# A change to a kernel

A Trainium2 kernel in raw Bass. Each change is traced through the code before it is run; then its result is given, and at the end why.

## The inputs

From the reference program:

~~~python
D_MODEL = 2048
BATCH = 1
SEQ = 512
DEPTH = 1
GRID_W = 64
ROPE_THETA = 10000.0
RMS_EPS = 1e-6
Q_BLOCK = 128
N_HEADS_A = 8
N_KV_A = 2
HEAD_DIM_A = 128
GROUPS_A = N_HEADS_A // N_KV_A
N_HEADS_B = 8
Q_LORA = 512
KV_LORA = 512
NOPE_DIM_B = 128
ROPE_DIM_B = 64
V_DIM_B = 128
QK_DIM_B = NOPE_DIM_B + ROPE_DIM_B
D_FF = ((8 * D_MODEL // 3 + 255) // 256) * 256
PLE_DIM = 256
COL_SIZES = (
    N_HEADS_A * HEAD_DIM_A,
    N_KV_A * HEAD_DIM_A,
    N_KV_A * HEAD_DIM_A,
    Q_LORA,
    KV_LORA,
    ROPE_DIM_B,
    D_MODEL,
    D_MODEL,
)
IN_COLS = sum(COL_SIZES)
SPLITS = tuple(int(s) for s in np.cumsum(COL_SIZES)[:-1])
kernel_name = "hybrid_gqa_mla_gated_encoder_block"
_drawn_inputs = setup_inputs
def setup_inputs(seed: int = 0) -> dict:
    key = jax.random.key(seed)
    ks = jax.random.split(key, 32)
    f32 = jnp.float32
    def w(k, shape, fan_in):
        return jax.random.normal(k, shape, f32) * (fan_in ** -0.5)
    def gain(k, n):
        return 1.0 + 0.02 * jax.random.normal(k, (DEPTH, n), f32)
    return {
        "x": jax.random.normal(ks[0], (BATCH, SEQ, D_MODEL), f32),
        "p": jax.random.normal(ks[1], (DEPTH, BATCH, SEQ, PLE_DIM), f32),
        "g_mix": gain(ks[2], D_MODEL),
        "w_in": w(ks[3], (DEPTH, D_MODEL, IN_COLS), D_MODEL),
        "q_norm_a": gain(ks[4], HEAD_DIM_A),
        "k_norm_a": gain(ks[5], HEAD_DIM_A),
        "q_a_norm": gain(ks[6], Q_LORA),
        "w_q_b": w(ks[7], (DEPTH, Q_LORA, N_HEADS_B * QK_DIM_B), Q_LORA),
        "kv_a_norm": gain(ks[8], KV_LORA),
        "w_kv_b": w(ks[9], (DEPTH, KV_LORA, N_HEADS_B * (NOPE_DIM_B + V_DIM_B)), KV_LORA),
        "w_a_out": w(ks[10], (DEPTH, N_HEADS_A * HEAD_DIM_A, D_MODEL), N_HEADS_A * HEAD_DIM_A),
        "w_b_out": w(ks[11], (DEPTH, N_HEADS_B * V_DIM_B, D_MODEL), N_HEADS_B * V_DIM_B),
        "w_o": w(ks[12], (DEPTH, D_MODEL, D_MODEL), D_MODEL),
        "g_ffn": gain(ks[13], D_MODEL),
        "w_gate_up": w(ks[14], (DEPTH, D_MODEL, 2 * D_FF), D_MODEL),
        "w_down": w(ks[15], (DEPTH, D_FF, D_MODEL), D_FF),
        "g_ple": gain(ks[16], D_MODEL),
        "w_ple_gate": w(ks[17], (DEPTH, D_MODEL, D_MODEL), D_MODEL),
        "w_ple_proj": w(ks[18], (DEPTH, PLE_DIM, D_MODEL), PLE_DIM),
        "g_ple_post": gain(ks[19], D_MODEL),
        "g_final": 1.0 + 0.02 * jax.random.normal(ks[20], (D_MODEL,), f32),
    }
def setup_inputs(seed=0):
    import zlib
    import numpy as np
    out = dict(_drawn_inputs(seed))
    spreads = {}
    factors = {'g_mix': 8.0,
     'q_norm_a': 8.0,
     'k_norm_a': 8.0,
     'q_a_norm': 8.0,
     'kv_a_norm': 8.0,
     'g_ffn': 4.1,
     'g_ple': 64.0,
     'g_ple_post': 55.248,
     'g_final': 8.263}
    for name, (base, spread) in spreads.items():
        noise = np.random.default_rng([zlib.crc32(name.encode()), seed]).standard_normal(out[name].shape)
        drawn = base * np.exp(spread * noise) if base else spread * noise
        out[name] = __import__('jax').numpy.asarray(drawn.astype(out[name].dtype))
    for name, factor in factors.items():
        out[name] = (out[name] * factor).astype(out[name].dtype)
    return out
~~~

## The kernel

This version passes the check below. Parts that the changes do not touch are left out, as marked.

~~~python
from contextlib import ExitStack
import numpy as np
import concourse.bass as bass
from concourse import mybir
F32 = mybir.dt.float32
F32R = mybir.dt.float32r
ALU = mybir.AluOpType
ACT = mybir.ActivationFunctionType
AX_X = mybir.AxisListType.X
P = 128
SEQ = 512
D = 2048
# ... lines 13 to 20 left out
FF = D_FF // P
# ... lines 22 to 27 left out
RAW = 4
# ... lines 29 to 37 left out
N_MERGE = N_B + 32
N_WO = N_MERGE + 16
# ... lines 40 to 47 left out
G_WO = G_MERGE + 8
G_E = G_WO + 8
G_PLE = G_E + 8
G_END = G_PLE + 8
UNITS = FF + 24
LAST_UNIT = UNITS - 1
A11, A21, A22, A12 = range(4)
B11_, T1_, T4_, B21_, T2_, B22_, T3_ = range(7)
ALPHA, BETA, DELTA, GAMMA = range(4)
BANK_OF = (ALPHA, GAMMA, DELTA, BETA, ALPHA, GAMMA, ALPHA)
def pairs(v):
    return 6 if v >= FF + 16 else 8
def generation(v):
    return 0 if v < FF else 1 + (v - FF) // 8
def first_unit(g):
    return 0 if g == 0 else FF + 8 * (g - 1)
# ... lines 64 to 70 stand in the diff
GAINS = 90
OP_Q, OP_KR, OP_B = 4, 12, 13
OPS_B = 4
def build(nc, xT, pT, gains, tables, mats, w_in, w_qb, w_kvb, w_a, w_b, w_o, w_gu, w_dn, w_dn6, w_pg, w_pp,
          outT):
    with ExitStack() as ctx:
        def sb(name, shape, dt=F32):
            return ctx.enter_context(nc.sbuf_tensor(name, shape, dt))
        def sem(name):
            return ctx.enter_context(nc.semaphore(name))
        raw = sb("raw", [P, RAW, COLS // P, KP, P])
        w_hi = sb("w_hi", [P, HL, COLS // P, KP, P], F32R)
        w_lo = sb("w_lo", [P, HL, COLS // P, KP, P], F32R)
        res = sb("res", [P, KD, SEQ])
        with nc.sbuf_tensor("tmp", [P, 4, SEQ], F32) as tmp:
# ... lines 86 to 88 left out
        with nc.sbuf_tensor("tab", [P, 4, SEQ], F32) as tab:
# ... lines 90 to 92 left out
        with nc.sbuf_tensor("rstd", [P, 3, SEQ], F32) as rstd:
# ... lines 94 to 97 left out
        gn = sb("gn", [P, GAINS])
# ... lines 99 to 103 left out
        with nc.sbuf_tensor("sum_r", [P, 2, SEQ], F32R) as sum_r:
            pass
        raw_6 = sb("raw_6", [P, 8 * P])
        with nc.sbuf_tensor("arena", [P, 32, 2, SEQ], F32R) as arena:
            pass
        r0, r3, r1, r2 = (arena[:, 8 * i:8 * i + 8] for i in range(4))
        emb = sb("emb", [P, KD, SEQ])
        sb("between", [P, 20, 2, SEQ])
        x_last = sb("x_last", [P, 2, SEQ])
# ... lines 113 to 115 left out
        ps = ctx.enter_context(nc.psum_tensor("ps", [P, 8, SEQ], F32))
# ... lines 117 to 120 left out
        raw_in = [sem(f"raw_in{i}") for i in range(RAW)]
        w_hi_done, w_lo_done, piece_used = sem("w_hi_done"), sem("w_lo_done"), sem("piece_used")
        emptied = sem("emptied")
# ... lines 124 to 146 left out
        mrg_sum, mrg_hi, mrg_lo = sem("mrg_sum"), sem("mrg_hi"), sem("mrg_lo")
        s_in = [sem(f"s_in{i}") for i in range(8)]
        sum_1_in = [sem(f"sum_1_in{i}") for i in range(2)]
        s_hi, s_lo, s_used, s_sum = sem("s_hi"), sem("s_lo"), sem("s_used"), sem("s_sum")
# ... lines 151 to 156 stand in the diff
        fill_hi, fill_lo, added = sem("fill_hi"), sem("fill_lo"), sem("added")
        emb_group, emb_normed = sem("emb_group"), sem("emb_normed")
        tail_tile, tail_emptied, tail_mul, tail_res = (sem("tail_tile"), sem("tail_emptied"), sem("tail_mul"),
# ... lines 160 to 165 left out
        def u_tile(k):
            return (r0 if k < 8 else r1)[:, k % 8]
# ... lines 168 to 176 left out
        def n_tile(k):
            return arena[:, N_AT[k]]
# ... lines 179 to 195 left out
        LAST_HI, LAST_LO = ([arena[:, i] for i in of] for of in ((8, 9, 10, 12), (13, 14, 16, 30)))
# ... lines 197 to 203 left out
        S_HI = [flat(w_hi[:, 0]), flat(w_hi[:, 1]), hi_2[:]]
        S_LO = [flat(w_lo[:, 0]), flat(w_lo[:, 1]), lo_2[:]]
        E_HI, E_LO = ([of[i] for i in (2, 1, 0, 1)] for of in (S_HI, S_LO))
        def as_4_by_256(slot):
            return slot.rearrange("p (t k c) -> p t k c", t=2, k=KP)
        def columns(v):
            return slice(0, pairs(v) * P)
        def ring(n):
            return (1, 0, 2)[n % 3]
        def operand(v, j):
            i = (A11, A21, A22, A12, A21, A12, A22)[j]
            return RAWS[raw_slot(v, i)][:, columns(v)]
        def x_slot(g, j):
            s, n = (7 * g + j) % 8, 6 if g == 3 else 8
            a = arena[:, 4 * s:4 * s + 4].rearrange("p u t c -> p (u t c)")
            return a[:, 0:n * 512].rearrange("p (t k c) -> p t k c", t=2, k=n)
        X_HALF = [slice(0, 256), slice(256, 512)]
        def hid_row(u, i):
# ... lines 222 to 230 stand in the diff
            first = 7 * (first_unit(g) - 1)
            at = {first: [(0, 0)], first + 1: [(0, 1)]}
            for j in range(1, 7):
# ... lines 234 to 237 left out
        for g in (1, 2, 3):
            for at, parts in fills(g).items():
                FILLS[at] = [(g, j, h) for j, h in parts]
# ... lines 241 to 245 left out
        def _(sp):
            def load(n, j, w, k0, col, cols=COLS):
                at = col * KP if isinstance(col, int) else sp.snap(col * KP)
                src = w[k0 // KP * P:(k0 // KP + 1) * P, bass.ds(at, cols * KP)]
                if not isinstance(n, int) or n >= RAW:
                    sp.wait_ge(w_lo_done, n - RAW + 1)
# ... lines 252 to 290 left out
            def gated_a_store(i, s):
                sp.wait_ge(emptied, G_MERGE if isinstance(i, int) and i == 7 else i * 3 + G_B + 5)
# ... lines 293 to 351 left out
            with sp.Fori(1, 8) as g:
                col = sp.snap(g * COLS)
                for j in range(4):
                    load(g * 4 + N_WO + j, j, w_o, 4 * j, col)
            def block_rows(v, i):
                if v < FF:
                    return w_gu[(4 * v + i) * P:(4 * v + i + 1) * P, :]
                if v < FF + 16:
                    at = (4 * (v - FF) + i) * P
                    return w_dn[at:at + P, :]
# ... lines 362 to 374 stand in the diff
                    sp.wait_ge(s_sum, 3 * (v - 2) + 1)
                elif i == A21:
                    sp.wait_ge(s_sum, 3 * (v - 2) + 3)
                elif i == A12:
                    sp.wait_ge(s_lo, 7 * (v - 2) + 6)
                else:
                    sp.wait_ge(s_lo, 7 * (v - 2) + 7)
                slot = raw_slot(v, i)
                sp.dma_start(RAWS[slot][:, columns(v)], block_rows(v, i)).then_inc(s_in[slot], 16)
# ... lines 384 to 388 left out
            def fill(g, j):
                sp.wait_ge(hid_out, 16 * min(8 * g, FF // 2))
                if j:
                    sp.wait_ge(s_used, 7 * (first_unit(g) - 1) + j)
                elif g == 1:
                    sp.wait_ge(xs_lo, 22)
                else:
                    sp.wait_ge(s_used, 7 * first_unit(g - 1))
                n = 6 if g == 3 else 8
                sp.dma_start(x_slot(g, j)[:, 1].bitcast(F32),
                             hid[g - 1, HID_BLOCK[j], :, 0:n, :]).then_inc(fill_in[j], 16)
            def residual_again(i):
                sp.wait_ge(h_out, 16 * 8)
                sp.dma_start(res[:, 4 * i:4 * i + 4, :],
                             h_dram[4 * i:4 * i + 4].rearrange("k p s -> p k s")).then_inc(h_in[i], 16)
            for v in range(UNITS):
# ... lines 405 to 422 stand in the diff
                    residual_again(3)
                if last_before:
                    fill(last_before, 3)
                if v == FF + 1:
                    sp.wait_ge(hid_out, 16 * (FF // 2 - 1))
                    residual_again(0)
                block_load(v, A21)
                block_load(v, A22)
                if last_before:
                    for j in range(4, 7):
                        fill(last_before, j)
                if v == FF + 2:
                    sp.wait_ge(hidden, FF)
                    residual_again(2)
                if v == FF + 1:
                    sp.wait_ge(hidden, FF - 1)
                    residual_again(1)
                if v >= 4 and v % 2 == 0 and v // 2 - 2 < FF // 2:
                    hidden_store(v // 2 - 2)
                for g in (1, 2, 3):
                    if v == first_unit(g) - 1:
                        fill(g, 0)
                if v == LAST_UNIT - 5:
                    sp.wait_ge(s_used, 7 * (FF + 16))
# ... lines 447 to 453 stand in the diff
                for j in range(4):
                    load(g * 4 + N_PLE + j, j, w_pg, 4 * j, col)
            o_v = outT.rearrange("p (h k s) -> p h k s", h=2, k=KD)
# ... lines 457 to 462 left out
        def _(pe):
            mm = nc.tensor.matmul
            def product(out, hi, lo, x, start, stop, more=False):
# ... lines 466 to 471 stand in the diff
                for k, x in enumerate(xs):
                    if before:
                        before(k)
                    for t in range(tiles):
                        i = product(ps[:, bank + t, :], w_hi[:, s, t, k], w_lo[:, s, t, k],
                                    x, first and k == 0, last and k == len(xs) - 1)
                i.then_inc(piece_used, 1)
            def free(g, lag=2):
                if not isinstance(g, int) or g >= lag:
                    pe.wait_ge(emptied, g - lag + 1)
            def total(norm, bank):
                if norm == 1:
                    pe.wait_ge(acc_done, SQUARES[norm])
                    mm(ps[:, bank, :], ones, sums(norm), start=True, stop=True).then_inc(tot_done, 1)
# ... lines 486 to 490 left out
                mm(ps[:, bank, :], ones_r[:], SUM_PARTS[norm][:, 1, :], start=False, stop=True).then_inc(tot_done, 1)
            def head_total(m):
                pe.wait_ge(hsq_lo, m + 1)
                mm(ps[:, 7, :], ones_r[:], SQ_PARTS[:, 0, :], start=True, stop=False)
                mm(ps[:, 7, :], ones_r[:], SQ_PARTS[:, 1, :], start=False, stop=True).then_inc(htot, 1)
# ... lines 496 to 499 left out
            def score(n, q_ops, k_ops, need, need_more=None):
# ... lines 501 to 503 left out
                pe.wait_ge(op_lo, need)
# ... lines 505 to 552 left out
            def rotary_key_group():
                free(2)
                for j in range(4):
                    pe.wait_ge(w_lo_done, N_KR + j + 1)
# ... lines 557 to 612 left out
            def mla_q(h, odd):
                pe.wait_ge(emptied, h * 3 + G_B - 1)
# ... lines 615 to 622 left out
            pe.wait_ge(emptied, G_LAT + 4)
            for j in range(2):
                piece(N_LAST_GATES + 4 + j, j, 0, u_pieces(2 + j), j == 0, False)
            pe.wait_ge(emptied, G_LAT + 5)
# ... lines 627 to 634 left out
            pe.wait_ge(emptied, G_B + 1)
# ... lines 636 to 639 left out
            def mla_head(pair, odd):
# ... lines 641 to 648 left out
                pe.wait_ge(emptied, h * 3 + G_B + 3)
# ... lines 650 to 654 left out
                pe.wait_ge(emptied, h * 3 + G_B + 4)
# ... lines 656 to 673 left out
            pe.wait_ge(emptied, G_B + 23)
# ... lines 675 to 679 left out
            pe.wait_ge(emptied, G_MERGE)
# ... lines 681 to 692 left out
            def w_o_group(g, n, s, pieces):
                free(g)
                for j in pieces:
                    pe.wait_ge(mrg_lo, 2 * j + 2)
                    piece(n + j, j, 2 * (1 - s), [m_tile(4 * j + k) for k in range(4)], j == 0, j == 3)
            with pe.Fori(0, 3) as i:
                for s in range(2):
                    w_o_group(i * 2 + G_WO + s, i * 8 + N_WO + 4 * s, s, range(4))
            w_o_group(G_WO + 6, N_WO + 24, 0, range(4))
            w_o_group(G_WO + 7, N_WO + 28, 1, range(3))
            pe.wait_ge(w_lo_done, N_WO + 32)
            hi, lo = as_4_by_256(S_HI[2]), as_4_by_256(S_LO[2])
            for k in range(4):
                for t in range(2):
                    i = product(ps[:, t, :], hi[:, t, k], lo[:, t, k], m_tile(12 + k), False, k == 3)
            i.then_inc(piece_used, 1)
            def n_group(g, n, pair):
                free(g, 4)
                for j in range(4):
                    piece(n + j, j, 2 * pair, [n_tile(4 * j + k) for k in range(4)], j == 0, j == 3)
            def down(g, n, pair0, need):
                pe.wait_ge(ff_lo, need)
                for d in range(8):
                    free(g + d, 4)
                    piece(n + d, d, 2 * ((pair0 + d) % 4), [r1[:, k] for k in range(4)], True, True)
            def strassen(v, j):
                n, w = 7 * v + j, v - FF
                if j == 0 and v == 1:
                    pe.wait_ge(emptied, G_E)
                elif j == 0 and v >= 2:
                    if w < 2:
                        pe.wait_ge(ff_sum, 2 * v - 2)
# ... lines 725 to 728 left out
                if j >= 4:
                    if v < FF:
                        pe.wait_ge(snap, 3 * v + j - 3)
                    else:
                        pe.wait_ge(added, 5 * w + j - 3)
                g = generation(v)
                if v == 0:
                    pe.wait_ge(xs_lo, (7, 8, 14, 14, 15, 16, 17)[j])
# ... lines 737 to 749 stand in the diff
                for j in range(7):
                    strassen(v, j)
                    if v == 0 and j == 5:
                        pe.wait_ge(emptied, G_E)
# ... lines 754 to 756 left out
            for g in range(8):
                if g == 2:
                    pe.wait_ge(added, 5 * 24)
                if g >= 4:
                    free(G_E + g, 4)
                pe.wait_ge(w_lo_done, N_E + g // 2 + 1)
                hi, lo = (of[g // 2].rearrange("p (k c) -> p k c", k=2) for of in (E_HI, E_LO))
# ... lines 764 to 769 left out
            def n_group(g, n, pair):
                free(g, 4)
                for j in range(4):
                    piece(n + j, j, 2 * pair, [n_tile(4 * j + k) for k in range(4)], j == 0, j == 3)
# ... lines 774 to 777 left out
            pe.wait_ge(emptied, G_PLE)
# ... lines 779 to 786 left out
            def last_tile(th, t, step=None):
                for j in range(4):
                    if step and j == 3:
                        step()
                    if th == 0 and t == 0:
                        pe.wait_ge(w_lo_done, LAST + j + 1)
                    hi, lo = as_piece(LAST_HI[j]), as_piece(LAST_LO[j])
# ... lines 794 to 798 left out
            def half_total(th):
                pe.wait_ge(emptied, G_PLE + 6 + th)
# ... lines 801 to 806 left out
                mm(out, ones, tab[:, 1, HALF[th]], start=False, stop=True).then_inc(tot_done, 1)
# ... lines 808 to 815 left out
        def _(act):
            def copy(out, in_, scale=1.0):
                return nc.scalar.activation(out, in_, ACT.Copy, scale=scale)
            def whi(n, j):
                count = (n - j) * 4 + 16
                act.wait_ge(raw_in[j], count)
                if isinstance(n, int) and n >= LAST:
                    act.wait_ge(piece_used, N_E + 4)
                    copy(as_piece(LAST_HI[j]), raw[:, j]).then_inc(w_hi_done, 1)
                    return
                if isinstance(n, int) and n == N_WO + 31:
                    act.wait_ge(mrg_sum, 8)
                    copy(S_HI[2], flat(raw[:, j])).then_inc(w_hi_done, 1)
                    return
                if isinstance(n, int) and N_E <= n < N_E + 3:
                    act.wait_ge(s_used, 7 * LAST_UNIT + 5 + n - N_E)
                    copy(E_HI[n - N_E], flat(raw[:, j])).then_inc(w_hi_done, 1)
# ... lines 833 to 835 left out
                copy(w_hi[:, j % HL], raw[:, j]).then_inc(w_hi_done, 1)
            def square(s, tile, sq, need, count):
                act.wait_ge(need, count)
# ... lines 839 to 841 left out
            def sum_split(norm):
                act.wait_ge(acc_done, SQUARES[norm])
                copy(SUM_PARTS[norm][:, 0, :], sums(norm)).then_inc(sum_hi, 1)
            def root(turn, bank, dst, width, t=slice(0, SEQ)):
# ... lines 846 to 849 left out
                nc.scalar.activation(rstd[:, dst, t], rstd[:, dst, t], ACT.Exp, scale=-0.5).then_inc(root_done, 1)
            sq_a = tmp[:, 2:4, :]
            sq_b = tab[:, 0:2, :]
            def head_square(m, tile, need, count):
                act.wait_ge(need, count)
                nc.scalar.activation(res[:, 13:14, :], tile, ACT.Square).then_inc(hsq, 1)
                act.wait_ge(hsq, m + 1)
                copy(SQ_PARTS[:, 0:1, :], res[:, 13:14, :]).then_inc(hsq_hi, 1)
# ... lines 858 to 1021 left out
            def mla_q_split(h, need):
                act.wait_ge(emptied, need)
                act.wait_ge(scores, h * 4 + 4 * HEADS)
                op_split(Q_B, res[:, 0, :], SB)
            def mla_pe_split(pair, odd):
                act.wait_ge(roped, pair + 12)
                for rows in (LOWER, UPPER):
                    op_split(PE_B[rows], res[UPPER if odd else LOWER, 6, :], SB)
            def mla_k_split(n, bank=0):
                act.wait_ge(piece_used, n + 1)
                copy(K_B[:, 0, :], ps[:, bank, :]).then_inc(k_hi, 1)
            def mla_v_copy(bank=1):
                copy(res[:, 3, :], ps[:, bank, :]).then_inc(v_copied, 1)
# ... lines 1035 to 1086 left out
            for p in range(8):
# ... lines 1088 to 1092 left out
                copy((r1 if p < 4 else r2)[:, 2 * p % 8:2 * p % 8 + 2, 0, :], tmp[:, 0:2, :]).then_inc(mrg_hi, 1)
            def hi(v, j):
# ... lines 1095 to 1097 left out
                elif j < 4:
                    act.wait_ge(s_in[raw_slot(v, (A11, None, A22, A12)[j])], raw_count(v))
                else:
                    act.wait_ge(s_sum, 3 * v + {4: 1, 5: 2, 6: 3}[j])
                if n < 3:
                    act.wait_ge(piece_used, N_WO + 30 + n)
                else:
                    act.wait_ge(s_used, n - 2)
                copy(S_HI[ring(n)][:, columns(v)], operand(v, j)).then_inc(s_hi, 1)
                for part in FILLS.get(n, []):
                    fill_split(*part)
            def fill_split(g, j, h):
                act.wait_ge(fill_in[j], 16 * g)
                x = fill_part(g, j, h)
                copy(x[:, 0], x[:, 1].bitcast(F32)).then_inc(fill_hi, 1)
            def x_split(j, out_k, in_, made=0, used=0):
# ... lines 1114 to 1117 left out
                copy(x_slot(0, j)[:, 0, out_k], in_).then_inc(xs_hi, 1)
            def h_store(g):
                act.wait_ge(emptied, G_WO + g + 1)
                act.dma_start(h_dram[2 * g:2 * g + 2].rearrange("k p s -> p k s"),
                              res[:, 2 * g:2 * g + 2, :]).then_inc(h_out, 16)
            def x_tiles(g):
                act.wait_ge(h_out, 16 * g + 16)
                for k in (2 * g, 2 * g + 1):
                    act.wait_ge(sq_done, 24 + k + 1)
                    copy(res[:, k, :], res[:, k, :], gn[:, G_FFN + k:G_FFN + k + 1]).then_inc(x_made, 1)
            LEFT, RIGHT = X_HALF
            SIX, TWO = slice(0, 6), slice(6, 8)
            def snap_s1(u):
                act.wait_ge(s_used, 7 * u + 1)
# ... lines 1132 to 1151 stand in the diff
                    act.wait_ge(s_used, 7 * LAST_UNIT + (1 if k < 11 else 2 if k < 14 else 3))
                copy(n_tile(k)[:, 0, :], res[:, k, :], gn[:, G_PLEN + k:G_PLEN + k + 1]).then_inc(u_hi, 1)
            ln_exp_table()
            for g in range(8):
                b, e = N_WO + 4 * g, g - 1
# ... lines 1157 to 1161 left out
                if g:
                    act.wait_ge(x_made, 2 * g)
# ... lines 1164 to 1166 left out
                else:
                    hi(0, 0)
                if 1 <= g <= 4:
                    x_split(T1_, two, res[:, 2 * e:2 * e + 2, LEFT], e + 1)
                if g < 7:
                    whi(b + 5, 1)
                if g >= 5:
                    x_split(T4_, two, res[:, 2 * e:2 * e + 2, LEFT], 3 * e - 5)
                if g == 7:
                    x_split(T2_, SIX, res[:, 0:6, LEFT], 12, N_WO + 29)
# ... lines 1177 to 1185 stand in the diff
                    hi(0, 3)
                for k in (2 * g, 2 * g + 1):
                    square(24 + k, res[:, k, :], sq_b, emptied, G_WO + g + 1)
            hi(0, 4)
            snap_s1(0)
            x_split(T2_, TWO, res[:, 6:8, LEFT], 15)
            hi(0, 5)
            snap_row(0)
            x_split(B22_, TWO, x_last[:, :, RIGHT])
            sum_split(3)
            x_split(T3_, TWO, res[:, 6:8, RIGHT], 16)
            hi(0, 6)
            for v in range(1, UNITS):
                for j in range(7):
                    hi(v, j)
                    if j == 0 and v <= FF:
                        snap_s2(v - 1)
                    if v == 1 and j == 0:
# ... lines 1204 to 1210 stand in the diff
                    if j == 5 and v < FF:
                        snap_row(v)
                    if v == FF + 18 and j in (2, 4):
                        act.wait_ge(p_in, 16)
                        copy(P_T[j // 2 - 1][:, 0, :], P_IN[:, j // 2 - 1, :]).then_inc(u_hi, 1)
                    if v in range(FF + 19, FF + 23) and j in (2, 4):
                        final_tile(2 * (v - FF - 19) + j // 2 - 1)
            def squares(first, count):
                for i in range(first, first + count):
                    k = i % 16
                    tile, need, count = ((res[:, k, :], added, 5 * (16 + k // 2) + 5) if i < 16 else
                                         (emb[:, k, :], emptied, G_E + k // 2 + 1))
                    square(40 + i, tile, sq_b, need, count)
            act.wait_ge(s_lo, 7 * UNITS)
# ... lines 1225 to 1241 left out
            def after_gate(g):
                for k in (2 * g, 2 * g + 1):
                    square(72 + k, res[:, k, :], sq_b, pg_res, g + 1)
                for k in (2 * g, 2 * g + 1):
                    copy(emb[:, k, :], res[:, k, :], gn[:, G_FIN + k:G_FIN + k + 1]).then_inc(gained, 1)
            for g in range(8):
                b = N_PLE + 4 * g
                def gate_here(i):
                    act.wait_ge(emptied, G_PLE + i + 1)
# ... lines 1251 to 1298 left out
            for th in range(2):
# ... lines 1300 to 1304 left out
                for k in (14, 15):
                    copy(emb[:, k, HALF[th]], res[:, k, HALF[th]], gn[:, G_FIN + k:G_FIN + k + 1]).then_inc(gained, 1)
# ... lines 1307 to 1310 left out
        def _(dve):
# ... lines 1312 to 1352 left out
            def recip(turn, norm, bank, r, width, t=slice(0, SEQ)):
                refined(rstd[:, r, t], sums(norm)[:, t], ps[:, bank, t], width, log_done, root_done, turn, refine,
                        rstd_done)
                dve.wait_ge(rstd_done, turn + 1)
# ... lines 1357 to 1653 left out
            def add_residual(d, pair, n):
                dve.wait_ge(piece_used, n + 1)
                r = res[:, 2 * d:2 * d + 2, :]
                tt(r, ps[:, 2 * pair:2 * pair + 2, :], r, ALU.add).then_inc(emptied, 1)
            def lo(v, j):
# ... lines 1659 to 1661 left out
                tt(S_LO[s][:, columns(v)], operand(v, j), S_HI[s][:, columns(v)], ALU.subtract).then_inc(s_lo, 1)
# ... lines 1663 to 1670 left out
            def sum_2(v):
                dve.wait_ge(s_lo, 7 * v + 2)
                out = a_raw(v, A21)
                tt(out, out, a_raw(v, A11), ALU.subtract).then_inc(s_sum, 1)
            def sum_4(v):
                dve.wait_ge(s_lo, 7 * v + 4)
                dve.wait_ge(s_sum, 3 * v + 1)
                tt(a_raw(v, A12), a_raw(v, A12), a_raw(v, A21), ALU.subtract).then_inc(s_sum, 1)
            def sum_3(v):
                tt(a_raw(v, A22), a_raw(v, A22), a_raw(v, A21), ALU.subtract).then_inc(s_sum, 1)
            def x_low(e, j, out_k, in_):
                dve.wait_ge(xs_hi, e + 1)
                x = x_slot(0, j)
                tt(x[:, 1, out_k], in_, x[:, 0, out_k], ALU.subtract).then_inc(xs_lo, 1)
            def t_step(out, a, b):
                tt(out, a, b, ALU.subtract).then_inc(t_made, 1)
            LEFT, RIGHT = X_HALF
            SIX, TWO = slice(0, 6), slice(6, 8)
            for g in range(8):
# ... lines 1690 to 1694 left out
                if 1 <= g <= 4:
                    x_low(2 * e, B11_, two, new[:, :, LEFT])
                    dve.wait_ge(xs_lo, 2 * e + 1)
                    t_step(new[:, :, LEFT], new[:, :, RIGHT], new[:, :, LEFT])
                if g >= 5:
                    x_low(2 * e, B21_, two, new[:, :, LEFT])
                    dve.wait_ge(xs_lo, 2 * e + 1)
# ... lines 1702 to 1723 left out
            dve.wait_ge(emptied, G_E)
            nc.vector.tensor_scalar(x_last[:, 0, :], res[:, 14, :], gn[:, G_FFN + 14:G_FFN + 15], None,
                                    ALU.mult).then_inc(x_14, 1)
            dve.wait_ge(x_14, 1)
            dve.wait_ge(x_made, 15)
# ... lines 1729 to 1734 left out
            lo(0, 3)
            sum_4(0)
            x_low(19, T2_, TWO, res[:, 6:8, LEFT])
            lo(0, 4)
            for q in (38, 39):
                dve.wait_ge(sq_done, q + 1)
                dve.wait_ge(acc_done, q)
                tt(acc[:], acc[:], sq_b[:, q % 2, :], ALU.add).then_inc(acc_done, 1)
            sum_3(0)
            lo(0, 5)
            x_low(20, B22_, TWO, x_last[:, :, RIGHT])
            t_step(res[:, 6:8, RIGHT], x_last[:, :, RIGHT], res[:, 6:8, RIGHT])
# ... lines 1747 to 1772 stand in the diff
                if u >= 4:
                    dve.wait_ge(hid_out, 16 * (u // 2 - 1))
# ... lines 1775 to 1781 stand in the diff
                tt(halves(b[:, 2]), b[:, 0:2, RIGHT], halves(b[:, 0]), ALU.subtract).then_inc(t_sum, 1)
            def t_2(u):
                b = hid_rows(u)
                dve.wait_ge(t_sum, 3 * (u // 2) + 1)
                tt(b[:, 3, LEFT], b[:, 1, RIGHT], b[:, 2, LEFT], ALU.subtract).then_inc(t_sum, 1)
            def t_4(u):
                b = hid_rows(u)
                dve.wait_ge(t_sum, 3 * (u // 2) + 2)
                tt(b[:, 3, RIGHT], b[:, 1, LEFT], b[:, 3, LEFT], ALU.subtract).then_inc(t_sum, 1)
            def add(v, need, before, rows, of):
                if 5 * (v - FF) + before > 0:
                    dve.wait_ge(added, 5 * (v - FF) + before)
                dve.wait_ge(s_used, need)
                tt(rows, of, rows, ALU.add).then_inc(added, 1)
# ... lines 1796 to 1809 left out
            def add_p4_p5(v):
                b = bank0(v)
                add(v, 7 * v + 3, -5, halves(out_rows(v)[1]), ps[:, b + DELTA:b + GAMMA + 1, LEFT])
            def add_u2(v):
                add(v, 7 * v + 5, -5, out_rows(v)[0][:, RIGHT], ps[:, bank0(v), LEFT])
            def final_low(k):
                gain_lo(n_tile(k), res[:, k, :], G_PLEN + k, 26 + k)
            for v in range(1, UNITS):
                lo(v, 0)
                if v <= FF:
                    gate_sum(v - 1)
                else:
                    add_c11_c12(v - 1)
                if 3 <= v <= FF + 1 and v % 2:
# ... lines 1824 to 1840 stand in the diff
                    final_low(2 * (v - FF - 19))
                if v == FF + 18:
                    dve.wait_ge(u_hi, 25)
                    tt(P_T[0][:, 1, :], P_IN[:, 0, :], P_T[0][:, 0, :], ALU.subtract).then_inc(u_lo, 1)
# ... lines 1845 to 1855 stand in the diff
                    dve.wait_ge(u_hi, 26)
                    tt(P_T[1][:, 1, :], P_IN[:, 1, :], P_T[1][:, 0, :], ALU.subtract).then_inc(u_lo, 1)
                lo(v, 5)
                lo(v, 6)
# ... lines 1860 to 1865 left out
            def add_squares(first, count):
                for s in range(40 + first, 40 + first + count):
# ... lines 1868 to 1871 left out
                    else:
                        dve.wait_ge(acc_done, s)
                        tt(sums(norm), sums(norm), sq_b[:, s % 2, :], ALU.add).then_inc(acc_done, 1)
# ... lines 1875 to 1886 left out
            for i in range(4):
                for e in (2 * i, 2 * i + 1):
# ... lines 1889 to 1892 left out
                    bank = 2 * ff_pair(G_E + e)
                    nc.vector.tensor_copy(emb[:, 2 * e:2 * e + 2, :],
                                          ps[:, bank:bank + 2, :]).then_inc(emptied, 1)
# ... lines 1896 to 1902 left out
            def emb_norm(g):
                for k in (2 * g, 2 * g + 1):
                    stt(emb[:, k, :], emb[:, k, :], gn[:, G_POST + k:G_POST + k + 1], rstd[:, 1, :],
                        ALU.mult, ALU.mult).then_inc(emb_normed, 1)
# ... lines 1907 to 1947 left out
            def tail_empty(th, t):
                dve.wait_ge(tail_tile, 2 * th + t + 1)
                tt(tmp[:, t, HALF[th]], ps[:, TAIL_PAIR[th] + t, HALF[th]], rstd[:, 2, HALF[th]],
                   ALU.mult).then_inc(tail_emptied, 1)
            def tail_add(th, t):
# ... lines 1953 to 1956 left out
                tt(x, x, emb[:, 14 + t, HALF[th]], ALU.mult).then_inc(tail_mul, 1)
                dve.wait_ge(tail_mul, m + 1)
                tt(r, r, x, ALU.add).then_inc(tail_res, 1)
            def finish(th, i):
# ... lines 1961 to 1963 left out
                tt(e, e, rstd[:, 0:1, HALF[th]].broadcast_to([P, b - a, 256]), ALU.mult).then_inc(fin_dve, 1)
# ... lines 1965 to 1980 left out
        def _(pool):
# ... lines 1982 to 2003 left out
            def sum_1(v):
                into, more = raw_slot(v, A21), raw_slot(v, A22)
# ... lines 2006 to 2075 left out
def kernel(**inputs):
# ... lines 2077 to 2080 left out
    down = down_blocks(a["w_down"][0])
# ... lines 2082 to 2101 left out
~~~

## The check

Each version is built for the chip and then run in the instruction-level simulator with its race detector on. The run must end, and the outputs must be finite and agree with the reference within bounds. A version can fail by a data race, a semaphore race, a deadlock, NaN or inf, wrong values, a read of memory that it has not written, or a refusal by the build. The simulator fills memory that was never written with NaN and refuses most reads of bytes that still belong to an earlier tile.

## Change 1, to the kernel above

~~~diff
--- before.py
+++ after.py
@@ -64,7 +64,7 @@
 def bank0(v):
     return 4 * ((v + 1) % 2)
 def raw_slot(v, i):
-    return (0, 1, 2, 3)[i] if v % 2 == 0 else (5, 7, 4, 6)[i]
+    return (0, 7, 5, 1)[i] if v % 2 == 0 else (2, 3, 4, 6)[i]
 def raw_count(v):
     return 16 * (v // 2 + 1)
 G_MIX, G_FFN, G_PLEN, G_POST, G_FIN, G_QA, G_KVA, G_QN, G_KN = 0, 16, 32, 48, 64, 80, 84, 88, 89
@@ -151,6 +151,7 @@
         h_out, x_made, x_14, t_made = sem("h_out"), sem("x_made"), sem("x_14"), sem("t_made")
         xs_hi, xs_lo = sem("xs_hi"), sem("xs_lo")
         snap, ff_sum, g_scaled, u_scaled = sem("snap"), sem("ff_sum"), sem("g_scaled"), sem("u_scaled")
+        g_folded, u_folded = sem("g_folded"), sem("u_folded")
         ff_act, hidden, t_sum, hid_out = sem("ff_act"), sem("hidden"), sem("t_sum"), sem("hid_out")
         h_in = [sem(f"h_in{i}") for i in range(4)]
         fill_in = [sem(f"fill_in{i}") for i in range(7)]
@@ -222,9 +223,10 @@
             return res[:, (0 if u // 2 % 2 == 0 else 12) + i, :]
         def hid_rows(u):
             return res[:, 0:4, :] if u // 2 % 2 == 0 else res[:, 12:16, :]
-        def ff_row(u, i):
-            return res[:, 4 + 4 * (u % 2) + i, :]
-        GS, US, GG, UU = range(4)
+        def gate_rows(u):
+            return res[:, 4 + 4 * (u % 2):6 + 4 * (u % 2), :]
+        def up_rows(u):
+            return res[:, 6 + 4 * (u % 2):8 + 4 * (u % 2), :]
         def halves(row):
             return row.rearrange("p (t c) -> p t c", t=2)
         def fills(g):
@@ -362,13 +364,14 @@
                 at = (4 * (v - FF - 16) + i) * P
                 return w_dn6[at:at + P, :]
             def block_load(v, i):
+                if v < 2 and raw_slot(v, i) < RAW:
+                    sp.wait_ge(w_lo_done, N_WO + 29 + raw_slot(v, i))
                 if v == 0:
-                    sp.wait_ge(w_lo_done, N_WO + 29 + i)
+                    if i == A21:
+                        sp.wait_ge(mrg_hi, 8)
                 elif v == 1:
                     if i == A22:
                         sp.wait_ge(acc_done, SQUARES[3])
-                    if i == A21:
-                        sp.wait_ge(mrg_hi, 8)
                     if i == A12:
                         sp.wait_ge(tot_done, 4)
                 elif i == A11:
@@ -405,18 +408,17 @@
                 last_before = {first_unit(g) + 1: g for g in (1, 2, 3)}.get(v)
                 if last_before:
                     fill(last_before, 1)
-                if v != 1:
-                    block_load(v, A11)
-                if last_before:
-                    fill(last_before, 2)
                 if v == 0:
-                    for i in (A21, A22, A12):
+                    for i in (A21, A22, A11, A12):
                         block_load(0, i)
-                    for i in (A21, A11, A22, A12):
+                    for i in (A11, A21, A22, A12):
                         block_load(1, i)
                     continue
                 if v == 1:
                     continue
+                block_load(v, A11)
+                if last_before:
+                    fill(last_before, 2)
                 block_load(v, A12)
                 if v == FF + 3:
                     sp.wait_ge(hid_out, 16 * (FF // 2))
@@ -447,7 +449,9 @@
                     sp.dma_start(P_IN, pT.rearrange("p (k s) -> p k s", s=SEQ)).then_inc(p_in, 16)
             for g in range(4):
                 src = w_pp[:, 1024 * g:1024 * g + 1024]
-                sp.wait_ge(s_lo, 7 * LAST_UNIT)
+                sp.wait_ge(s_lo, 7 * LAST_UNIT + (0 if g < 2 else 5))
+                if g >= 2:
+                    sp.wait_ge(s_sum, 3 * LAST_UNIT + 3)
                 sp.dma_start(flat(raw[:, g]), src).then_inc(raw_in[g], 16)
             with sp.Fori(0, 8) as g:
                 col = sp.snap(g * COLS)
@@ -466,6 +470,9 @@
                 mm(out, hi, x[:, 0, :], start=start, stop=False, skip_group_check=more)
                 mm(out, hi, x[:, 1, :], start=False, stop=False, skip_group_check=more)
                 return mm(out, lo, x[:, 0, :], start=False, stop=stop, skip_group_check=more)
+            def product_by_parts(out, hi, lo, x, start, stop, more):
+                mm(out, hi, x, start=start, stop=False, skip_group_check=more)
+                return mm(out[:, 1], lo, x[:, 0], start=False, stop=stop, skip_group_check=more)
             def piece(n, j, bank, xs, first, last, tiles=2, before=None):
                 pe.wait_ge(w_lo_done, n + 1)
                 s = j % HL
@@ -737,13 +744,18 @@
                 elif g and v == first_unit(g):
                     pe.wait_ge(fill_lo, 14 * (g - 1) + 2 * j + 2)
                 pe.wait_ge(s_lo, n + 1)
-                x, out = x_slot(g, j), ps[:, bank0(v) + BANK_OF[j], X_HALF[0]]
+                x, bank = x_slot(g, j), ps[:, bank0(v) + BANK_OF[j]]
+                out, parts = bank[:, X_HALF[0]], bank.rearrange("p (t c) -> p t c", t=2)
                 hi, lo = S_HI[ring(n)], S_LO[ring(n)]
                 for k in range(pairs(v)):
                     if v == 0 and k == 6 and j >= 2:
                         pe.wait_ge(xs_lo, (18, 19, 20, 21, 22)[j - 2])
                     c = slice(k * P, k * P + P)
-                    i = product(out, hi[:, c], lo[:, c], x[:, :, k], j < 4 and k == 0, k == pairs(v) - 1, j >= 4)
+                    if v < FF:
+                        i = product_by_parts(parts, hi[:, c], lo[:, c], x[:, :, k], j < 4 and k == 0,
+                                             k == pairs(v) - 1, j >= 4)
+                    else:
+                        i = product(out, hi[:, c], lo[:, c], x[:, :, k], j < 4 and k == 0, k == pairs(v) - 1, j >= 4)
                 i.then_inc(s_used, 1)
             pe.wait_ge(op_lo, OP_B + OPS_B * HEADS)
             for v in range(UNITS):
@@ -1132,20 +1144,23 @@
                 if u == 0:
                     act.wait_ge(xs_lo, 17)
                 if u >= 2:
-                    act.wait_ge(ff_sum, 2 * (u - 2) + 1)
-                copy(halves(ff_row(u, GS))[:, 0], ps[:, bank0(u) + ALPHA, LEFT]).then_inc(snap, 1)
+                    act.wait_ge(hidden, u - 1)
+                copy(gate_rows(u)[:, 0], ps[:, bank0(u) + ALPHA]).then_inc(snap, 1)
             def snap_row(u):
                 act.wait_ge(s_used, 7 * u + 3)
+                if u == 0:
+                    act.wait_ge(xs_lo, 22)
                 if u >= 2:
-                    act.wait_ge(ff_sum, 2 * (u - 2) + 2)
+                    act.wait_ge(hidden, u - 1)
                 b = bank0(u)
-                copy(halves(ff_row(u, US)), ps[:, b + DELTA:b + GAMMA + 1, LEFT]).then_inc(snap, 1)
+                copy(up_rows(u), ps[:, b + DELTA:b + GAMMA + 1]).then_inc(snap, 1)
             def snap_s2(u):
                 act.wait_ge(s_used, 7 * u + 5)
-                copy(halves(ff_row(u, GS))[:, 1], ps[:, bank0(u) + ALPHA, LEFT]).then_inc(snap, 1)
+                copy(gate_rows(u)[:, 1], ps[:, bank0(u) + ALPHA]).then_inc(snap, 1)
             def gate_act(u):
                 act.wait_ge(g_scaled, u + 1)
-                nc.scalar.activation(ff_row(u, GG), ff_row(u, GG), ACT.Silu).then_inc(ff_act, 1)
+                g = gate_rows(u)[:, :, LEFT]
+                nc.scalar.activation(g, g, ACT.Silu).then_inc(ff_act, 1)
             def final_tile(k):
                 act.wait_ge(added, 5 * (16 + k // 2) + 5)
                 if k >= 8:
@@ -1177,9 +1192,11 @@
                     x_split(B22_, SIX, res[:, 8:14, RIGHT], 0, N_WO + 30)
                     hi(0, 1)
                     x_split(T3_, SIX, res[:, 0:6, RIGHT], 0, N_WO + 31)
+                if g == 7:
+                    act.wait_ge(emptied, G_E)
+                    copy(x_last[:, 1, :], res[:, 15, :], gn[:, G_FFN + 15:G_FFN + 16]).then_inc(x_made, 1)
                 h_store(g)
                 if g == 7:
-                    copy(x_last[:, 1, :], res[:, 15, :], gn[:, G_FFN + 15:G_FFN + 16]).then_inc(x_made, 1)
                     hi(0, 2)
                     x_split(T4_, TWO, t4_last[:, :, LEFT], 15)
                     x_split(B21_, TWO, x_last[:, :, LEFT])
@@ -1204,7 +1221,7 @@
                         root(3, 1, 0, D)
                     if v == 1 and j == 1:
                         nc.scalar.preload_act_table(ACT.Silu)
-                    if j == 2 and v <= FF:
+                    if j == 3 and v <= FF:
                         gate_act(v - 1)
                     if j == 3 and v < FF:
                         snap_s1(v)
@@ -1747,26 +1764,34 @@
             sum_low(3)
             x_low(21, T3_, TWO, res[:, 6:8, RIGHT])
             lo(0, 6)
+            def by_token(r):
+                return rstd[:, r, :].rearrange("p (t c) -> p t c", t=2)
             def gate_sum(u):
-                if u == 0:
-                    dve.wait_ge(xs_lo, 22)
                 dve.wait_ge(snap, 3 * u + 3)
                 dve.wait_ge(s_used, 7 * u + 6)
-                b = bank0(u)
-                tt(halves(ff_row(u, GG)), halves(ff_row(u, GS)), ps[:, b + BETA:b + GAMMA + 1:2, LEFT],
-                   ALU.add).then_inc(ff_sum, 1)
+                b, g = bank0(u), gate_rows(u)
+                tt(g, g, ps[:, b + BETA:b + GAMMA + 1:2], ALU.add).then_inc(ff_sum, 1)
+            def gate_fold(u):
+                dve.wait_ge(ff_sum, 2 * u + 1)
+                g = gate_rows(u)
+                tt(g[:, :, LEFT], g[:, :, LEFT], g[:, :, RIGHT], ALU.add).then_inc(g_folded, 1)
             def gate_scale(u):
-                dve.wait_ge(ff_sum, 2 * u + 1)
-                tt(ff_row(u, GG), ff_row(u, GG), rstd[:, 0, :], ALU.mult).then_inc(g_scaled, 1)
+                dve.wait_ge(g_folded, u + 1)
+                g = gate_rows(u)[:, :, LEFT]
+                tt(g, g, by_token(0), ALU.mult).then_inc(g_scaled, 1)
             def up_sum(u):
                 dve.wait_ge(snap, 3 * u + 2)
                 dve.wait_ge(s_used, 7 * u + 7)
-                b = bank0(u)
-                tt(halves(ff_row(u, UU)), halves(ff_row(u, US)),
-                   ps[:, b:b + 1, LEFT].broadcast_to([P, 2, 256]), ALU.add).then_inc(ff_sum, 1)
+                b, r = bank0(u), up_rows(u)
+                tt(r, r, ps[:, b:b + 1].broadcast_to([P, 2, SEQ]), ALU.add).then_inc(ff_sum, 1)
+            def up_fold(u):
+                dve.wait_ge(ff_sum, 2 * u + 2)
+                r = up_rows(u)
+                tt(r[:, :, LEFT], r[:, :, LEFT], r[:, :, RIGHT], ALU.add).then_inc(u_folded, 1)
             def up_scale(u):
-                dve.wait_ge(ff_sum, 2 * u + 2)
-                tt(ff_row(u, UU), ff_row(u, UU), rstd[:, 0, :], ALU.mult).then_inc(u_scaled, 1)
+                dve.wait_ge(u_folded, u + 1)
+                r = up_rows(u)[:, :, LEFT]
+                tt(r, r, by_token(0), ALU.mult).then_inc(u_scaled, 1)
             def hidden_tile(u):
                 dve.wait_ge(ff_act, u + 1)
                 dve.wait_ge(u_scaled, u + 1)
@@ -1775,7 +1800,8 @@
                 if u == 2:
                     dve.wait_ge(sq_done, SQUARES[3])
                     dve.wait_ge(h_out, 16 * 8)
-                tt(hid_row(u, u % 2), ff_row(u, GG), ff_row(u, UU), ALU.mult).then_inc(hidden, 1)
+                tt(halves(hid_row(u, u % 2)), gate_rows(u)[:, :, LEFT], up_rows(u)[:, :, LEFT],
+                   ALU.mult).then_inc(hidden, 1)
             def t_1_3(u):
                 dve.wait_ge(hidden, u + 1)
                 b = hid_rows(u)
@@ -1824,17 +1850,18 @@
                     t_2(v - 2)
                 lo(v, 1)
                 sum_2(v)
-                if v == 1:
-                    recip(3, 3, 1, 0, D)
                 if v <= FF:
-                    gate_scale(v - 1)
+                    gate_fold(v - 1)
                 else:
                     add_u3(v - 1)
                 if 3 <= v <= FF + 1 and v % 2:
                     t_4(v - 2)
                 lo(v, 2)
+                if v == 1:
+                    recip(3, 3, 1, 0, D)
                 if v <= FF:
                     up_sum(v - 1)
+                    gate_scale(v - 1)
                 if v >= FF:
                     add_p1(v)
                 if v in range(FF + 19, FF + 23):
@@ -1845,11 +1872,13 @@
                 lo(v, 3)
                 sum_4(v)
                 if v <= FF:
-                    up_scale(v - 1)
+                    up_fold(v - 1)
                 lo(v, 4)
                 sum_3(v)
                 if v >= FF:
                     add_p4_p5(v)
+                if v <= FF:
+                    up_scale(v - 1)
                 if v in range(FF + 19, FF + 23):
                     final_low(2 * (v - FF - 19) + 1)
                 if v == FF + 18:
~~~

### Trace

1. The diff, in order.
   - `raw_slot`: even units use slots (0,7,5,1), odd units (2,3,4,6), for A11, A21, A22, A12.
   - New semaphores `g_folded` and `u_folded`.
   - `ff_row` becomes `gate_rows` and `up_rows`, pairs of whole res rows: 4..7 for even u, 8..11 for odd u.
   - `block_load`: the `w_lo_done` wait is keyed by slot for v < 2, and `mrg_hi` moves to unit 0's A21.
   - SP load order for units 0 and 1 changes, and the w_pp loads get later waits for raw 2 and 3.
   - PE: `product_by_parts` for v < FF fills 512 columns of a bank.
   - ACT: the snaps copy whole banks, wait on `hidden`, and `snap_row(0)` gains `act.wait_ge(xs_lo, 22)`. `gate_act` moves from j == 2 to j == 3, and the x_last copy moves before `h_store(7)`.
   - DVE: folds are added, the scales and the `recip` move, and `gate_sum` loses its `xs_lo` wait.

2. Constants. D_FF = 5632, so FF = 44, UNITS = 68 and LAST_UNIT = 67, an odd unit. Per parity the four slots are distinct and the two sets are disjoint, so each slot is loaded once per two units. `raw_count(v)` = 16*(v//2+1) still fits: 16 for v = 0 and 1, 272 for v = 32, 544 for v = 67.

3. First loads. Can unit 0's A21 land in slot 7 too early? It waits `mrg_hi` 8, where the load into slot 7 formerly also stood behind `w_lo_done` N_WO+32. The w_o load n = N_WO+31 ahead of it on SP waits `w_lo_done` N_WO+28. That lo write reuses a two-deep w_lo slot, so it needs earlier pieces consumed, and piece N_WO+3 waited `mrg_lo` 8. The merge tiles are therefore finished. Slots 0 to 3 wait N_WO+29 to N_WO+32, one per slot, which matches the last w_o pieces. Slot 5's memory stands in left-out lines.

4. End of the units. Unit 67 holds A11 in raw 2 and A21 in raw 3. Does w_pp overwrite them early? For g >= 2, SP waits `s_lo` 7*67+5 and `s_sum` 3*67+3. Operand j = 4 is the last lo split of A21, and sum_3 is its last reader among the sums; A11 is done with at sum_2. Raw 0 and 1 belong to unit 66, finished at `s_lo` 7*67. The reuse is ordered.

5. The PE form. `x` is [P,2,256] (high, low), so the first matmul puts hi·x_high in the left half of the bank and hi·x_low in the right. The second adds lo·x_high to the right half. Left plus right equals the former three-term product. N = 512 fp32 is exactly one 2 KiB bank, within the Trainium skill's PSUM limit. The start matmul clears the written bits of the whole bank, whichever columns it covers, so no column keeps an old written bit. For j >= 4 nothing starts, and the whole bank accumulates after the snap waits. Whether the builder objects to a stop on a half bank is not decided by printed lines.

6. `snap_s1(0)` now writes all of res row 4, where formerly it wrote the left half. Is row 4's right half still read by `x_split(T3_, SIX, res[:, 0:6, RIGHT], ...)` and its low part? The kept `act.wait_ge(xs_lo, 17)` covers T3's first six, because PE's table `(7, 8, 14, 14, 15, 16, 17)` puts T3 at 17. That closes it.

7. `snap_row(0)` now writes res rows 6 and 7 whole. T2's, B22's and T3's last two remain to be split around then, and T3's read is `res[:, 6:8, RIGHT]`. The added line is `if u == 0: act.wait_ge(xs_lo, 22)`. Question: who brings `xs_lo` to 22, and where does that stand relative to this wait?

8. Count of splits. g = 1..4 gives B11 and T1: 8. g = 5..7 gives B21 and T4: 6, total 14. T2, B22 and T3 SIX: 17. T4, B21, T2, B22 and T3 TWO: 22. DVE agrees: `x_low(19, T2_, TWO, ...)`, `x_low(20, B22_, TWO, ...)`, `x_low(21, T3_, TWO, ...)`. So `xs_lo` 22 is the increment of `x_low(21, ...)`, the very last, and its first line is `dve.wait_ge(xs_hi, e + 1)`, that is `xs_hi` >= 22.

9. ACT's order, on lines outside every hunk: `hi(0, 4)`, `snap_s1(0)`, `x_split(T2_, TWO, ...)`, `hi(0, 5)`, `snap_row(0)`, `x_split(B22_, TWO, x_last[:, :, RIGHT])`, `sum_split(3)`, `x_split(T3_, TWO, res[:, 6:8, RIGHT], 16)`, `hi(0, 6)`. At `snap_row(0)` only 20 splits have been issued, so `xs_hi` is 20. B22's and T3's splits, numbers 21 and 22, are behind it on the same queue.

10. Run by hand. ACT passes `s_used` 3 and stops at `xs_lo` >= 22. DVE does `x_low(19)`, bringing `xs_lo` to 20, goes on to `x_low(20)`, and waits `xs_hi` 21, which only the ACT queue behind the stopped wait can give. PE goes no further than unit 0's later operands, which want `xs_lo` 21 and 22. The Trainium skill's overview gives each engine one instruction stream with its own program counter, and its PSUM page calls the ScalarE queue strict FIFO, so the later split cannot overtake. Is there another `xs_lo` source? The 22 counted splits match the indices 0..21 exactly, and the old `gate_sum(0)` waited on the same 22 from DVE, after all x_low calls, where it was harmless.

11. Remaining places, briefly. `hidden` >= u-1 in the snaps is met by `hidden_tile(u-2)` and covers both row pairs of that parity. Each fold waits its `ff_sum`, each scale its fold, and `gate_act` its `g_scaled`. These chains are consistent but lie behind the stop.

12. Weighing. The cycle between ACT's `xs_lo` 22 wait and DVE's `xs_hi` 21 wait is certain on every schedule and comes in unit 0, before any output. No earlier race shows in the printed lines. The forecast is that the run stops with ACT and DVE waiting on each other.

Verdict before the run: it deadlocks (chance of passing: 3 in 100).

### Result

The version deadlocked.

~~~text
DeadlockException: Deadlock detected!
simulate(): machine quiescent with 15 timeline(s) still parked — deadlock:
  Core 0: ACT waits for DVE, DVE waits for ACT.
  The program has branches, so an instruction said to be still to come may never run.
  Core 0: ACT is stuck at I-17065 (Activation, kernel.py:830): xs_lo (Sem190) is 20 and must be >= 22. DVE I-20961 (TensorTensor, kernel.py:1701) would 
~~~

## Trying a fix

Steps 9 and 10: ACT's `xs_lo` (Sem190) stands at 20 and must be >= 22, in `snap_row(0)`; the message is cut at DVE's own wait. The guard is needed, so the snap must stand behind both remaining splits, still ahead of PE's j == 5.

~~~diff
--- before.py
+++ after.py
@@ -1208,8 +1208,8 @@
             x_split(T2_, TWO, res[:, 6:8, LEFT], 15)
             hi(0, 5)
-            snap_row(0)
             x_split(B22_, TWO, x_last[:, :, RIGHT])
             sum_split(3)
             x_split(T3_, TWO, res[:, 6:8, RIGHT], 16)
+            snap_row(0)
             hi(0, 6)
             for v in range(1, UNITS):
~~~

With splits 21 and 22 issued first, DVE can finish `x_low(21, ...)` before it needs `hi(0, 6)`, so the kept wait is met and rows 6 and 7 are free. PE's j == 5 waits for the second `snap`; no printed wait of the moved splits needs that product. Left-out lines of `x_split` and `sum_low` could hide one. Later faults, such as slot 5's earlier load or the half-bank stop, remain possible, which lowers the chance. Chance of passing: 77 in 100.

The patched version passed the check.

The run confirms the reordering, in the simulator; the patched version was not run on a chip. The patch cures the fault: `xs_lo` 22 still guards rows 6 and 7. The price is a later place in the order: `snap_row(0)`, and with it PE's j = 5, now follows both splits and `sum_split(3)`. "the snap must stand behind both" holds only while it writes rows 6 and 7. The forecast's worry about `x_split` and `sum_low` was a guess at left-out lines.

## Why change 1 failed

The rule is that a wait may not stand ahead, on a strict FIFO queue, of an instruction that its own count needs, even when another engine makes the increment. It comes from the code's order and the Trainium skill's PSUM page. A chip would hang too, since no other increment can come.

In the kernel before the change, `snap_row(0)` wrote res row 5 alone, and DVE waited for `xs_lo` 22 in `gate_sum(0)`, after `x_low(21, ...)`.

The trace in hindsight. The forecast was right; steps 8 to 10 decided it.

Step 7 is false in "T2's, B22's and T3's last two remain to be split": on ACT, T2's split is issued before `snap_row(0)`, so two remain there, as step 9 has it. Step 10 leaves out that PE's j = 5 first needs `snap` 2, from the stopped `snap_row(0)` itself.

Step 3 left slot 5's memory to left-out lines, and its two-deep `w_lo` rests on the unprinted `HL`; the patched version's run reported no fault there. Step 5's doubt about a stop on half a bank is settled as regards the build, since the failing version was built and simulated. The later chains of step 11 lay behind the stop in that version and ran to the end in the patched version.

To carry over. When a wait is added or moved, check that whatever its count needs from the wait's own queue, directly or through a second engine, is issued ahead of the wait there. Here the count was 22 while only 20 of the splits stood before the wait.
